# Two-layer transformer forward pass with sparse, then differential attention, and MLPs

A Trainium2 kernel in Tile, and a series of changes to it. Each change is traced through the code, then its result is given.

The kernel carries 256 tokens of width 2048 through two layers, with three-branch sparse attention in the first, differential attention in the second, and an MLP after each. Operands are split into a rounded high part and a low remainder in F32R, and `mm3` adds three products of the parts in PSUM. Weights stream by the SP queue through the "raw", "wh" and "wl" slots. `manual_schedule` makes PE and SP run in the order in which the code emits their instructions, and a task heap on an emission clock slips attention heads between projection matmuls at each `tick()`, limited by the counters `s_q`, `s_s`, `s_p` and `s_o`. Tracked dependencies on tiles, and the slots of each tag, order the other engines.

## The inputs

The reference program's inputs, by name, type and shape:

~~~text
x: float32 [1, 256, 2048]
attn_norm_g: float32 [2, 2048]
mlp_norm_g: float32 [2, 2048]
final_norm_g: float32 [2048]
nsa_w_in: float32 [1, 2048, 5168]
nsa_cmp_pos: float32 [1, 2, 32, 128]
nsa_cmp_w1: float32 [1, 2, 4096, 512]
nsa_cmp_w2: float32 [1, 2, 512, 128]
nsa_w_out: float32 [1, 2048, 2048]
kv_norm_g: float32 [2048]
kv_w_shared: float32 [2048, 1024]
diff_w_q: float32 [1, 2048, 2048]
diff_lambda: float32 [1, 4, 64]
diff_subln_g: float32 [1, 128]
diff_w_out: float32 [1, 2048, 2048]
mlp_w_up: float32 [2, 2048, 8192]
mlp_w_down: float32 [2, 8192, 2048]
~~~

## The kernel

This version passes the check below.

~~~python
import heapq
import math
from contextlib import ExitStack
import concourse.bass as bass
import concourse.tile as tile
from concourse import mybir
from concourse._compat import with_exitstack
F32 = mybir.dt.float32
F32R = mybir.dt.float32r
AF = mybir.ActivationFunctionType
ALU = mybir.AluOpType
AX = mybir.AxisListType
P = 128
S = 256
D = 2048
NH = 16
DFF = 8192
EPS = 1e-6
NEG = -3.0e38
FLOOR = -1.0e38
WAIT_A = (2.0, 12.5, 4.0, 1.5, 7.0)
WAIT_B = (1.0, 8.5, 5.0, 5.5, 9.0, 7.0)
LAMBDA_INIT = 0.8 - 0.6 * math.exp(-0.3 * 1)
@with_exitstack
def kernel_body(
    ctx: ExitStack,
    tc: tile.TileContext,
    x_in: bass.AP,
    attn_norm_g: bass.AP,
    mlp_norm_g: bass.AP,
    final_norm_g: bass.AP,
    nsa_w_in: bass.AP,
    nsa_cmp_pos: bass.AP,
    nsa_cmp_w1: bass.AP,
    nsa_cmp_w2: bass.AP,
    nsa_w_out: bass.AP,
    kv_norm_g: bass.AP,
    kv_w_shared: bass.AP,
    diff_w_q: bass.AP,
    diff_lambda: bass.AP,
    diff_subln_g: bass.AP,
    diff_w_out: bass.AP,
    mlp_w_up: bass.AP,
    mlp_w_down: bass.AP,
    consts: bass.AP,
    out: bass.AP,
):
    nc = tc.nc
    cp = ctx.enter_context(tc.tile_pool(name="cp", bufs=1))
    sm = ctx.enter_context(tc.tile_pool(name="sm", bufs=2))
    sb = ctx.enter_context(tc.tile_pool(name="sb", bufs=2))
    pp = ctx.enter_context(tc.tile_pool(name="pp", bufs=2, space=bass.MemoryType.PSUM))
    uid = [0]
    def name(s):
        uid[0] += 1
        return f"{s}_{uid[0]}"
    BUFS = dict(raw=4, wh=4, wl=4, big=4, kv=4, q=3, qth=2, qtl=2, sa=2, sbt=2,
                psh=1, psl=1, pwh=1, pwl=1,
                ss=2, rs=2, rb=1, nrs=1, mx=3, den=3, sq=2)
    SMALL = ("ss", "rs", "nrs", "mx", "den", "sq")
    def T(shape, tag, dt=F32):
        return (sm if tag in SMALL else sb).tile(shape, dt, tag=tag, name=name(tag), bufs=BUFS[tag])
    PB = dict(acc=4, tp=4)
    def PT(tag):
        return pp.tile([P, 512], F32, tag=tag, name=name(tag), bufs=PB[tag])
    clock = [0.0]
    tasks = []
    seq = [0]
    class Task:
        def __init__(self, gen):
            self.gen = gen
            self.done = False
    def put(task, delay):
        seq[0] += 1
        heapq.heappush(tasks, (clock[0] + delay, seq[0], task))
    def spawn(gen, delay=0.0):
        task = Task(gen)
        put(task, delay)
        return task
    def step():
        _, _, task = heapq.heappop(tasks)
        try:
            put(task, next(task.gen))
        except StopIteration:
            task.done = True
    def tick():
        if tasks and tasks[0][0] <= clock[0]:
            step()
    def drain(*todo):
        for task in todo:
            while not task.done:
                clock[0] = max(clock[0], tasks[0][0])
                step()
    class Slots:
        def __init__(self, n):
            self.n = n
        def take(self):
            while self.n == 0:
                yield 0.3
            self.n -= 1
        def give(self):
            self.n += 1
    s_q, s_s, s_p, s_o = Slots(2), Slots(2), Slots(1), Slots(1)
    def mm(o, l, r, start, stop, shared=False):
        nc.tensor.matmul(o, lhsT=l, rhs=r, start=start, stop=stop, skip_group_check=shared)
        clock[0] += max(o.shape[-1], 256) / 2400.0
    def transpose(o, i, idn):
        nc.tensor.transpose(o, i, idn)
        clock[0] += 0.11
    def mm3(o, lh, ll, rh, rl, start, stop):
        mm(o, lh, rh, start, False)
        mm(o, lh, rl, False, False)
        mm(o, ll, rh, False, stop)
    def split(h, l, src, scale=None):
        if scale is None:
            nc.scalar.activation(h, src, AF.Copy)
            nc.vector.tensor_tensor(l, src, h.bitcast(F32), ALU.subtract)
        else:
            nc.scalar.activation(h, src, AF.Copy, scale=scale)
            nc.vector.scalar_tensor_tensor(l, src, scale, h.bitcast(F32), ALU.mult, ALU.subtract)
    ctx.enter_context(tc.manual_schedule(engines={mybir.EngineType.PE, mybir.EngineType.SP}))
    cst = cp.tile([P, 640], F32, name="cst")
    ident = cst[:, 0:128]
    cmask = cst[:, 128:384]
    vmask = cst[:, 384:448]
    cm2 = cmask.rearrange("p (a q) -> p a q", a=2)
    cosA = cst[:, 448:512].rearrange("p (t r) -> p t r", t=2)
    sinA = cst[:, 512:576].rearrange("p (t r) -> p t r", t=2)
    cosB = cst[:, 576:608].rearrange("p (t r) -> p t r", t=2)
    sinB = cst[:, 608:640].rearrange("p (t r) -> p t r", t=2)
    grow_a = T([32, P], "psh")
    nc.scalar.dma_start(ident, consts[:, 0:128])
    nc.scalar.dma_start(grow_a, attn_norm_g.rearrange("l (k p) -> (l k) p", p=P))
    x = [cp.tile([P, 2, 512], F32, name=f"x{c}") for c in range(4)]
    xv = x_in[0].rearrange("(t p) c -> p t c", p=P)
    grow = T([P, P], "psl")
    nc.vector.memset(grow, 0.0)
    nc.gpsimd.dma_start(grow[0:32, :], mlp_norm_g.rearrange("l (k p) -> (l k) p", p=P))
    nc.gpsimd.dma_start(grow[32:48, :], kv_norm_g.rearrange("(k p) -> k p", p=P))
    nc.gpsimd.dma_start(grow[48:49, :], diff_subln_g)
    nc.gpsimd.dma_start(grow[64:128, :], nsa_cmp_pos[0].rearrange("j l d -> (j l) d"))
    gates = cp.tile([P, 2, 48], F32, name="gates")
    gcol = cp.tile([P, 32], F32, name="gcol")
    gcol2 = cp.tile([P, P], F32, name="gcol2")
    pcol = gcol2[:, 64:128]
    lnh = cp.tile([P, 2], F32, name="lnh")
    nc.gpsimd.memset(lnh, -0.5)
    warm = cp.tile([P, 2], F32, name="warm")
    nc.scalar.activation(warm, lnh, AF.Exp)
    def g_attn(layer, k):
        return gcol[:, layer * 16 + k:layer * 16 + k + 1]
    def g_mlp(layer, k):
        return gcol2[:, layer * 16 + k:layer * 16 + k + 1]
    def g_kv(k):
        return gcol2[:, 32 + k:33 + k]
    plan = []
    def add_units(w, rows, c0):
        for r in rows:
            plan.append(w[r * 512:(r + 1) * 512, c0:c0 + 512])
    win = nsa_w_in[0]
    for c in (4, 5):
        add_units(win, range(4), c * 512)
    order_c = [(6, 0, 0), (7, 0, 4), (8, 1, 0), (9, 1, 4)]
    for c, j, u0 in order_c:
        for u in range(4):
            add_units(win, [u], c * 512)
            add_units(nsa_cmp_w1[0, j], [u0 + u], 0)
    for c in range(4):
        add_units(win, range(4), c * 512)
    def out_order():
        return ([(0, 0), (1, 0), (0, 1), (1, 1), (2, 0), (2, 1), (3, 0), (3, 1)] + [(2, 2), (3, 2), (0, 2), (1, 2)]
                + [(c, 3) for c in range(4)])
    OUT_FIRST = {(c, 0) for c in range(4)} | {(c, 2) for c in range(4)} | {(2, 3), (3, 3)}
    OUT_LAST = {(c, 1) for c in range(4)} | {(2, 2), (3, 2)} | {(c, 3) for c in range(4)}
    for c, g in out_order():
        add_units(nsa_w_out[0], [g], c * 512)
    def down_order(last):
        if not last:
            return [(c, u) for c in range(4) for u in range(4)]
        return ([(c, u) for c in range(2) for u in range(4)] + [(c, u) for c in (2, 3) for u in range(3)]
                + [(2, 3), (3, 3)])
    def mlp_plan(layer):
        for G in range(4):
            for c in range(4):
                add_units(mlp_w_up[layer], range(4), G * 2048 + c * 512)
            for c, u in down_order(layer == 1 and G == 3):
                add_units(mlp_w_down[layer], [4 * G + u], c * 512)
    mlp_plan(0)
    for c in range(2):
        add_units(kv_w_shared, range(4), c * 512)
    for c in range(4):
        add_units(diff_w_q[0], range(4), c * 512)
    for c, g in out_order():
        add_units(diff_w_out[0], [g], c * 512)
    mlp_plan(1)
    raws = {}
    units = {}
    pos = dict(raw=0, split=0, use=0)
    def issue_raw():
        i = pos["raw"]
        if i >= len(plan):
            return
        pos["raw"] += 1
        hv = []
        for hf in range(2):
            r = T([P, 2, 512], "raw")
            src = plan[i][hf * 256:(hf + 1) * 256].rearrange("(k p) c -> p k c", p=P)
            if i == 0:
                for k in range(2):
                    nc.sync.dma_start(r[:, k, :], src[:, k, :])
                    if hf == k == 0:
                        nc.sync.dma_start(x[0][:, :, 256:512], xv[:, :, 256:512])
            else:
                nc.sync.dma_start(r, src)
            hv.append(r)
        raws[i] = hv
    def issue_split():
        i = pos["split"]
        if i >= len(plan):
            return
        pos["split"] += 1
        us = []
        for r in raws.pop(i):
            h = T([P, 2, 512], "wh", F32R)
            l = T([P, 2, 512], "wl", F32R)
            if i == 0:
                for k in range(2):
                    split(h[:, k, :], l[:, k, :], r[:, k, :])
            else:
                split(h, l, r)
            us.append((h, l))
        units[i] = us
    def advance():
        with tc.high_priority():
            while pos["raw"] < min(len(plan), pos["use"] + 4):
                issue_raw()
            while pos["split"] < min(len(plan), pos["use"] + 2):
                issue_split()
    def next_unit():
        advance()
        i = pos["use"]
        pos["use"] += 1
        return units.pop(i)
    def unit_mm(us, ps, lhs, start, stop, ts_=(0, 1)):
        for kk in range(4):
            wh, wl = us[kk // 2]
            h, l = lhs(kk)
            for t in ts_:
                ts = slice(t * P, (t + 1) * P)
                mm3(ps[t], h[:, ts], l[:, ts], wh[:, kk % 2, :], wl[:, kk % 2, :],
                    start and kk == 0, stop and kk == 3)
                tick()
    def new_stats():
        return T([P, 2, 4], "ss"), T([P, 2], "rs")
    def stat_tile(ss, c, t):
        junk = T([P, 512], "sa")
        nc.scalar.activation(junk, x[c][:, t, :], AF.Square, accum_out=ss[:, t, c:c + 1])
    def stat_chunk(ss, c):
        for t in range(2):
            stat_tile(ss, c, t)
    def finish_stats(ss, rs):
        nc.vector.tensor_reduce(rs, ss, AX.X, ALU.add)
        nc.vector.tensor_scalar(rs, rs, 1.0 / D, EPS, ALU.mult, ALU.add)
        nc.gpsimd.tensor_tensor(rs, rs, lnh[:, 0:rs.shape[1]], ALU.pow)
    def xt_chunk(c, sets):
        for pr in range(2):
            if pr:
                yield 0.8
            tp = PT("tp")
            for kk in range(2):
                k = pr * 2 + kk
                for t in range(2):
                    transpose(tp[:, kk * 256 + t * P:kk * 256 + (t + 1) * P],
                                        x[c][:, t, k * P:(k + 1) * P], ident)
            for gf, xt in sets:
                for kk in range(2):
                    k = c * 4 + pr * 2 + kk
                    split(xt[k // 8][:, k % 8, 0, :], xt[k // 8][:, k % 8, 1, :],
                          tp[:, kk * 256:(kk + 1) * 256], gf(k))
    def new_xt(early=False):
        if early:
            ts = [T([P, 4224], "big", F32R) for _ in range(2)]
            return [t[:, 120:4216].rearrange("p (k s q) -> p k s q", k=8, s=2) for t in ts]
        return [T([P, 8, 2, S], "big", F32R) for _ in range(2)]
    def rope(dst, src, n, rot, ct, stb):
        h = rot // 2
        sv = src.rearrange("p t (n d) -> p t n d", n=n)
        dv = dst.rearrange("p t (n d) -> p t n d", n=n)
        b = T([P, 2, n, rot], "rb")
        for t in range(2):
            nc.gpsimd.tensor_tensor(b[:, t, :, 0:h], sv[:, t, :, h:rot],
                                    stb[:, t, None, 0:h].to_broadcast([P, n, h]), ALU.mult)
            nc.gpsimd.tensor_tensor(b[:, t, :, h:rot], sv[:, t, :, 0:h],
                                    stb[:, t, None, h:rot].to_broadcast([P, n, h]), ALU.mult)
        rv = dv[:, :, :, 0:rot]
        nc.gpsimd.tensor_tensor(rv, sv[:, :, :, 0:rot], ct[:, :, None, :].to_broadcast([P, 2, n, rot]), ALU.mult)
        nc.gpsimd.tensor_tensor(rv, rv, b, ALU.add)
    def evac_tok(ps, rs):
        o = T([P, 2, 512], "q")
        for t in range(2):
            nc.scalar.activation(o[:, t, :], ps[t], AF.Copy, scale=rs[:, t:t + 1])
        return o
    def transpose_k(src, th, tl):
        for pr in range(2):
            if pr:
                yield 0.8
            tp = PT("tp")
            for hh in range(2):
                for t in range(2):
                    h = pr * 2 + hh
                    transpose(tp[:, hh * 256 + t * P:hh * 256 + (t + 1) * P],
                              src[:, t, h * P:(h + 1) * P], ident)
            hs = slice(2 * pr, 2 * pr + 2)
            split(th[:, hs], tl[:, hs], tp.rearrange("p (h t q) -> p h t q", h=2, t=2))
    def split_v(ps, rs, vh, vl):
        for t in range(2):
            split(vh[:, t, :], vl[:, t, :], ps[t], rs[:, t:t + 1])
    def new_kv(*shape):
        return T([P, *shape], "kv", F32R)
    idle = T([P, 512], "q", F32R)
    nc.vector.memset(idle.bitcast(F32), 0.0)
    tp = PT("tp")
    for i in range(8):
        nc.tensor.matmul(tp, lhsT=idle[:, 0:128], rhs=idle, start=i == 0, stop=i == 7)
    with tc.high_priority():
        for c in range(4):
            if c == 0:
                nc.sync.dma_start(x[0][:, :, 0:256], xv[:, :, 0:256])
            else:
                nc.sync.dma_start(x[c], xv[:, :, c * 512:(c + 1) * 512])
            if c < 2:
                issue_raw()
    tp = PT("tp")
    transpose(tp[:, 0:32], grow_a, ident[0:32, 0:32])
    nc.vector.tensor_copy(gcol, tp[:, 0:32])
    gsub = cp.tile([P, 1], F32, name="gsub")
    def late_columns():
        tp = PT("tp")
        transpose(tp[:, 0:128], grow, ident)
        nc.vector.tensor_copy(gcol2, tp[:, 0:128])
        nc.vector.tensor_scalar(gsub, gcol2[:, 48:49], 1.0 - LAMBDA_INIT, None, ALU.mult)
        yield 0.0
    ss, rs = new_stats()
    xt = new_xt()
    xts = [spawn(xt_chunk(c, [(lambda k: g_attn(0, k), xt)]), 5.5 * c - 2.0) for c in range(4)]
    with tc.high_priority():
        drain(xts[0])
    nc.gpsimd.tensor_copy(ss.rearrange("p t c -> p (t c)"), xt[0][:, 3, 1, 0:8].bitcast(F32))
    nrs = T([P, 2], "nrs")
    spawn(late_columns(), 10.0)
    gw = T([P, 16, 48], "q")
    def xlhs(h, l, base):
        return lambda kk: (h[:, base + kk, :], l[:, base + kk, :])
    def xtlhs(xt, base):
        return lambda kk: (xt[(base + kk) // 8][:, (base + kk) % 8, 0, :], xt[(base + kk) // 8][:, (base + kk) % 8, 1, :])
    def proj(xt, between=None, before=None):
        ps = [PT("acc"), PT("acc")]
        for u in range(4):
            if before is not None:
                drain(before[u])
                tick()
            unit_mm(next_unit(), ps, xtlhs(xt, 4 * u), u == 0, u == 3)
            if between is not None:
                between(u)
        return ps
    def make_X(tok, X, j):
        yield 2.0
        ya = [T([P, 16, 4, 15], "q") for _ in range(2)]
        for pr in range(2):
            if pr:
                yield 1.5
            tp = PT("tp")
            for hh in range(2):
                for t in range(2):
                    h = pr * 2 + hh
                    transpose(tp[:, hh * 256 + t * P:hh * 256 + (t + 1) * P],
                                        tok[:, t, h * P:(h + 1) * P], ident)
            tv = tp.rearrange("p (h q) -> p h q", h=2)
            for a in range(2):
                src = tv[:, :, 16 * a:16 * a + 240].rearrange("p h (n b) -> p b h n", b=16)
                pb = pcol[:, j * 32 + 16 * a:j * 32 + 16 * a + 16]
                nc.vector.tensor_tensor(ya[a][:, :, 2 * pr:2 * pr + 2, :], src,
                                        pb[:, :, None, None].to_broadcast([P, 16, 2, 15]), ALU.add)
        for a in range(2):
            split(X[:, 16 * a:16 * a + 16, 0:60], X[:, 16 * a:16 * a + 16, 60:120],
                  ya[a].rearrange("p b h n -> p b (h n)"))
    def load_tables():
        nc.sync.dma_start(cst[:, 128:640], consts[:, 128:640])
        yield 0.0
    def load_gw():
        nc.sync.dma_start(gw, win[:, 5120:5168].rearrange("(k p) c -> p k c", p=P))
        yield 0.0
    spawn(load_gw(), 8.0)
    spawn(load_tables(), 30.0)
    X, tX = [], []
    for j in range(2):
        ps = proj(xt, before=None if j else xts)
        if j == 0:
            for c in range(4):
                stat_chunk(ss, c)
            finish_stats(ss, rs)
            nc.vector.tensor_scalar(nrs, rs, -1.0, None, ALU.mult)
        tok = evac_tok(ps, rs)
        X.append(T([P, 32, 120], "big", F32R))
        tX.append(spawn(make_X(tok, X[j], j)))
    gwp = [T([P, 8, 96], tag, F32R) for tag in ("wh", "wl")]
    for i in range(2):
        split(gwp[i][:, :, 0:48], gwp[i][:, :, 48:96], gw[:, 8 * i:8 * i + 8, :])
    def make_gates():
        ps = PT("tp")
        for k in range(16):
            w = gwp[k // 8][:, k % 8, :]
            mm(ps[0:96, 0:256], w, xt[k // 8][:, k % 8, 0, :], k == 0, False)
            mm(ps[0:96, 0:256], w, xt[k // 8][:, k % 8, 1, :], False, k == 15)
        z = T([96, 256], "psh")
        nc.scalar.activation(z, ps[0:96, 0:256], AF.Copy)
        yield 1.0
        tp = PT("tp")
        for t in range(2):
            transpose(tp[:, t * 96:(t + 1) * 96], z[:, t * P:(t + 1) * P], ident[0:96, 0:96])
        tv = tp[:, 0:192].rearrange("p (t c) -> p t c", t=2)
        nc.scalar.activation(gates, tv[:, :, 48:96], AF.Copy)
        nc.vector.tensor_tensor(gates, gates, tv[:, :, 0:48], ALU.add)
        for t in range(2):
            nc.scalar.activation(gates[:, t, :], gates[:, t, :], AF.Exp, scale=nrs[:, t:t + 1])
        nc.vector.tensor_scalar(gates, gates, 1.0, None, ALU.add)
        nc.vector.reciprocal(gates, gates)
    tG = spawn(make_gates())
    drain(tG)
    w2t = T([P, 2, 4, P], "q")
    w2 = [w2t[:, j] for j in range(2)]
    for j in range(2):
        nc.gpsimd.dma_start(w2[j], nsa_cmp_w2[0, j].rearrange("(k p) d -> p k d", p=P))
    kch = cp.tile([P, P], F32R, name="kch")
    kcl = cp.tile([P, P], F32R, name="kcl")
    vch = cp.tile([P, 4, P], F32R, name="vch")
    vcl = cp.tile([P, 4, P], F32R, name="vcl")
    def cmp_units(j, cps, first):
        def f(u):
            drain(tX[j])
            us = next_unit()
            for kk in range(4):
                l = first * 4 + u * 4 + kk
                wh, wl = us[kk // 2]
                mm(cps[0:120, :], X[j][:, l, :], wh[:, kk % 2, :], l == 0, False)
                mm(cps[0:120, :], X[j][:, l, :], wl[:, kk % 2, :], False, l == 31)
                tick()
        return f
    def compress_tail(cps, j):
        hs = T([120, 512], "sa")
        nc.scalar.activation(hs, cps[0:120, :], AF.Copy)
        yield 1.5
        tp = PT("tp")
        for k in range(4):
            transpose(tp[:, k * 120:(k + 1) * 120], hs[:, k * P:(k + 1) * P],
                                ident[0:120, 0:120])
        tv = tp[:, 0:480].rearrange("p (k c) -> p k c", k=4)
        u = T([P, 4, 60], "pwh")
        v = T([P, 4, 60], "pwl")
        nc.scalar.activation(v, tv[:, :, 60:120], AF.Copy)
        nc.vector.tensor_tensor(u, tv[:, :, 0:60], v, ALU.add)
        nc.gpsimd.tensor_tensor(v, u, u, ALU.mult)
        nc.vector.tensor_scalar(v, v, 0.044715, 1.0, ALU.mult, ALU.add)
        nc.gpsimd.tensor_tensor(v, v, u, ALU.mult)
        nc.scalar.activation(v, v, AF.Tanh, scale=math.sqrt(2.0 / math.pi))
        nc.vector.tensor_scalar(v, v, 1.0, None, ALU.add)
        gel = T([P, 4, 4, 32], "psh")
        nc.vector.memset(gel, 0.0)
        nc.gpsimd.tensor_tensor(gel.rearrange("p k h n -> p (k h) n")[:, :, 0:15],
                                u.rearrange("p k (h n) -> p (k h) n", n=15),
                                v.rearrange("p k (h n) -> p (k h) n", n=15), ALU.mult)
        gvs = []
        if j == 1:
            for h, tag in enumerate(("sa", "sa", "psl", "pwh")):
                gv = T([P, 4, 4, 32], tag)
                nc.gpsimd.tensor_copy(gv, gel[:, :, h, None, :].to_broadcast([P, 4, 4, 32]))
                gvs.append(gv)
        yield 10.0 if j == 0 else 16.0
        if j == 0:
            tp = PT("tp")
            for k in range(4):
                mm(tp[:, 0:128], w2[0][:, k, :], gel[:, k].rearrange("p h n -> p (h n)"), k == 0, k == 3)
            split(kch, kcl, tp[:, 0:128], half)
        else:
            tp = PT("tp")
            for h in range(4):
                gv = gvs[h]
                for k in range(4):
                    mm(tp[:, h * P:(h + 1) * P], gv[:, k].rearrange("p r n -> p (r n)"),
                       w2[1][:, k, :], k == 0, k == 3)
            split(vch.rearrange("p h d -> p (h d)"), vcl.rearrange("p h d -> p (h d)"), tp, half)
    half = cp.tile([P, 1], F32, name="half")
    nc.gpsimd.memset(half, 0.5)
    def project_k(ps, th, tl):
        t_ = evac_tok(ps, rs)
        rope(t_, t_, 4, 32, cosA, sinA)
        yield 6.0
        yield from transpose_k(t_, th, tl)
    ready = []
    kkh, kkl = new_kv(4, 4, P), new_kv(4, 4, P)
    vvh, vvl = new_kv(2, 2, 512), new_kv(2, 2, 512)
    for j in range(2):
        cps = PT("acc")
        ps = proj(xt, cmp_units(j, cps, 0))
        ready.append(spawn(project_k(ps, kkh[:, :, j::2, :], kkl[:, :, j::2, :])))
        tick()
        ps = proj(xt, cmp_units(j, cps, 4))
        split_v(ps, rs, vvh[:, j], vvl[:, j])
        ready.append(spawn(compress_tail(cps, j)))
        tick()
    oth, otl = T([P, 16, 256], "big", F32R), T([P, 16, 256], "big", F32R)
    scA = 128 ** -0.5
    def nsa_head(hd, qr, qo):
        g, i = hd // 4, hd % 4
        yield from s_q.take()
        tp = PT("tp")
        for s_, src in ((0, qr), (2, qo)):
            for t in range(2):
                transpose(tp[:, (s_ + t) * P:(s_ + t + 1) * P], src[:, t, i * P:(i + 1) * P], ident)
        qh = T([P, 4, P], "qth", F32R)
        ql = T([P, 4, P], "qtl", F32R)
        split(qh.rearrange("p a q -> p (a q)"), ql.rearrange("p a q -> p (a q)"), tp)
        yield WAIT_A[0]
        yield from s_s.take()
        A = PT("tp")
        mm3(A, qh[:, 3, :], ql[:, 3, :], kkh[:, g], kkl[:, g], True, True)
        B = PT("tp")
        mm3(B[:, 0:256], qh[:, 2, :], ql[:, 2, :], kkh[:, g, 0:2], kkl[:, g, 0:2], True, True)
        n = slice(g * 32, (g + 1) * 32)
        mm3(B[:, 256:288], qh[:, 0, :], ql[:, 0, :], kch[:, n], kcl[:, n], True, True)
        mm3(B[:, 288:320], qh[:, 1, :], ql[:, 1, :], kch[:, n], kcl[:, n], True, True)
        s_q.give()
        sA = T([P, 512], "sa")
        sB = T([P, 320], "sbt")
        mx = T([P, 6], "mx")
        den = T([P, 6], "den")
        sv = sA.rearrange("p (a q) -> p a q", a=4)
        Av = A.rearrange("p (a q) -> p a q", a=4)
        spec = [
            (1, sB[:, 0:128], B[:, 0:128], cmask[:, 128:256], 1),
            (2, sB[:, 128:256], B[:, 128:256], cmask[:, 128:256], 2),
            (0, sB[:, 256:288], B[:, 256:288], vmask[:, 0:32], 0),
            (3, sB[:, 288:320], B[:, 288:320], vmask[:, 32:64], 0),
            (4, sv[:, 0::2, :], Av[:, 0::2, :], cm2, 1),
            (5, sv[:, 1::2, :], Av[:, 1::2, :], cm2, 2),
        ]
        for ix, so, si, mk, _ in spec:
            nc.vector.tensor_tensor_reduce(so, si, mk, 1.0, FLOOR, ALU.add, ALU.max, mx[:, ix:ix + 1])
        nc.vector.tensor_scalar(mx, mx, -scA, None, ALU.mult)
        for ix, so, si, mk, _ in spec:
            nc.scalar.activation(so, so, AF.Exp, bias=mx[:, ix:ix + 1], scale=scA, accum_out=den[:, ix:ix + 1])
        nc.vector.tensor_scalar(den, den, 1e-30, None, ALU.max)
        nc.vector.reciprocal(den, den)
        dv = den.rearrange("p (t b) -> p t b", t=2)
        nc.vector.tensor_tensor(dv, dv, gates[:, :, hd * 3:hd * 3 + 3], ALU.mult)
        for ix, so, si, mk, _ in spec:
            nc.vector.tensor_scalar(so, so, den[:, ix:ix + 1], None, ALU.mult)
        yield WAIT_A[1]
        yield from s_p.take()
        pts = []
        for br, srcs in enumerate((
            (sB[:, 0:128], sA[:, 0:128], sB[:, 160:288], sB[:, 192:320]),
            (sB[:, 128:256], sA[:, 128:256], sA[:, 384:512], sA[:, 256:384]),
        )):
            tp = PT("tp")
            for s_, src in enumerate(srcs):
                transpose(tp[:, s_ * P:(s_ + 1) * P], src, ident)
            ph = T([P, 512], ("psh", "pwh")[br], F32R)
            pl = T([P, 512], ("psl", "pwl")[br], F32R)
            split(ph, pl, tp)
            pts.append((ph, pl))
        s_s.give()
        yield WAIT_A[2]
        o = PT("tp")
        ds = slice(g * P, (g + 1) * P)
        cr = slice(96, 128)
        (ph, pl), (wph, wpl) = pts
        mm3(o[:, 0:256], vvh[:, 0, 0, ds], vvl[:, 0, 0, ds], ph[:, 0:256], pl[:, 0:256], True, False)
        mm3(o[:, 0:256], vch[cr, g, :], vcl[cr, g, :], ph[cr, 256:512], pl[cr, 256:512], False, False)
        mm3(o[:, 0:256], vvh[:, 1, 0, ds], vvl[:, 1, 0, ds], wph[:, 0:256], wpl[:, 0:256], False, False)
        mm3(o[:, 128:256], vvh[:, 1, 1, ds], vvl[:, 1, 1, ds], wph[:, 256:384], wpl[:, 256:384], False, False)
        mm3(o[:, 128:256], vvh[:, 0, 1, ds], vvl[:, 0, 1, ds], wph[:, 384:512], wpl[:, 384:512], False, True)
        s_p.give()
        split(oth[:, hd, :], otl[:, hd, :], o[:, 0:256])
    line = []
    def heads(fn, g, space, *args):
        while len(line) < 4 * g:
            yield 0.5
        for i in range(4):
            line.append(spawn(fn(g * 4 + i, *args)))
            yield space
    for g in range(4):
        ps = proj(xt)
        qr = evac_tok(ps, rs)
        qo = T([P, 2, 512], "q")
        for t in range(2):
            nc.scalar.activation(qo[:, t].rearrange("p (n d) -> p n d", d=128)[:, :, 32:128],
                                 ps[t].rearrange("p (n d) -> p n d", d=128)[:, :, 32:128],
                                 AF.Copy, scale=rs[:, t:t + 1])
        rope(qo, qr, 4, 32, cosA, sinA)
        if g == 0:
            drain(*ready)
        spawn(heads(nsa_head, g, WAIT_A[3], qr, qo), WAIT_A[4])
    def out_proj(oth, otl, sets, ss):
        done = []
        pss = {}
        for c, g in out_order():
            while len(line) < 4 * g + 4:
                clock[0] = max(clock[0], tasks[0][0])
                step()
            drain(*line[4 * g:4 * g + 4])
            if (c, g) in OUT_FIRST:
                pss[c] = [PT("acc"), PT("acc")]
            ps = pss[c]
            unit_mm(next_unit(), ps, xlhs(oth, otl, 4 * g), (c, g) in OUT_FIRST, (c, g) in OUT_LAST)
            if (c, g) in OUT_LAST:
                for t in range(2):
                    nc.vector.tensor_tensor(x[c][:, t, :], x[c][:, t, :], ps[t], ALU.add)
            if g == 3:
                done.append(spawn(xt_chunk(c, sets()), 3.5))
                stat_chunk(ss, c)
        line.clear()
        return done
    def up_unit(us, ps, xt, k0):
        for pair in range(2):
            for kk in range(4):
                wh, wl = us[kk // 2]
                k = k0 + kk
                both = xt[k // 8][:, k % 8].rearrange("p s q -> p (s q)")
                for b in (2 * pair, 2 * pair + 1):
                    bs = slice(b * P, (b + 1) * P)
                    mm(ps[b], wh[:, kk % 2, bs], both, k == 0, False)
                    mm(ps[b][:, 0:S], wl[:, kk % 2, bs], both[:, 0:S], False, k == 15)
                tick()
    def mlp(layer, xt, rs, last_hook, before):
        r2 = T([P, 2], "nrs")
        nc.vector.tensor_tensor(r2, rs, rs, ALU.mult)
        for G in range(4):
            hid = []
            for c in range(4):
                ps = [PT("acc" if c % 2 == 0 else "tp") for _ in range(4)]
                for u in range(4):
                    if G == 0 and c == 0:
                        drain(before[u])
                        tick()
                    up_unit(next_unit(), ps, xt, 4 * u)
                r = T([P, 4, S], "q")
                h = new_kv(2, 4, S)
                for b in range(4):
                    nc.scalar.activation(r[:, b, :], ps[b][:, S:2 * S], AF.Copy)
                    nc.vector.tensor_tensor(r[:, b, :], r[:, b, :], ps[b][:, 0:S], ALU.add)
                    nc.vector.scalar_tensor_tensor(r[:, b, :], r[:, b, :], 0.0, r[:, b, :], ALU.max, ALU.mult)
                    split(h[:, 0, b, :], h[:, 1, b, :], r[:, b, :])
                hid.append(h)
            def residual(c, t):
                nc.vector.scalar_tensor_tensor(x[c][:, t, :], pss[c][t], r2[:, t:t + 1], x[c][:, t, :],
                                               ALU.mult, ALU.add)
            pss = {}
            final = layer == 1 and G == 3
            kept = {}
            for c, u in down_order(final):
                if u == 0:
                    tag = "tp" if c >= 2 and G < 3 else "acc"
                    pss[c] = [PT(tag), PT(tag)]
                lhs = xlhs(hid[u][:, 0], hid[u][:, 1], 0)
                if final and c >= 2 and u == 3:
                    kept[c] = (next_unit(), lhs)
                    continue
                unit_mm(next_unit(), pss[c], lhs, u == 0, u == 3)
                if u == 3:
                    for t in range(2):
                        residual(c, t)
                    if G == 3:
                        last_hook(c)
            if final:
                for t in range(2):
                    for c in (2, 3):
                        unit_mm(kept[c][0], pss[c], kept[c][1], False, True, (t,))
                        residual(c, t)
                        stat_tile(ssf, c, t)
                    finish_tile(t)
    ss, rs2 = new_stats()
    box = {}
    def sets_mlp(layer):
        def f():
            if "xt" not in box:
                box["xt"] = new_xt(True)
            return [(lambda k: g_mlp(layer, k), box["xt"])]
        return f
    done = out_proj(oth, otl, sets_mlp(0), ss)
    finish_stats(ss, rs2)
    mxt = box.pop("xt")
    ssd, rsd = new_stats()
    def hook0(c):
        if "kv" not in box:
            box["kv"] = new_xt()
            box["dq"] = new_xt()
        xts.append(spawn(xt_chunk(c, [(g_kv, box["kv"]), (lambda k: g_attn(1, k), box["dq"])]), 3.5))
        stat_chunk(ssd, c)
    xts = []
    mlp(0, mxt, rs2, hook0, done)
    finish_stats(ssd, rsd)
    lamt = T([P, 256], "sbt")
    nc.gpsimd.dma_start(lamt, diff_lambda.rearrange("b f d -> b (f d)").to_broadcast([P, 256]))
    lv = lamt.rearrange("p (a b d) -> p a b d", a=2, b=2)
    lp = T([P, 2, 64], "pwl")
    nc.vector.tensor_tensor(lp, lv[:, :, 0, :], lv[:, :, 1, :], ALU.mult)
    lam2 = cp.tile([P, 2], F32, name="lam2")
    nlam = cp.tile([P, 1], F32, name="nlam")
    nc.vector.tensor_reduce(lam2, lp, AX.X, ALU.add)
    nc.scalar.activation(lam2, lam2, AF.Exp)
    nc.vector.tensor_tensor(nlam, lam2[:, 1:2], lam2[:, 0:1], ALU.subtract)
    nc.vector.tensor_scalar(nlam, nlam, -LAMBDA_INIT, None, ALU.add)
    kxt, dxt = box.pop("kv"), box.pop("dq")
    ps = proj(kxt, before=xts)
    t_ = evac_tok(ps, rsd)
    rope(t_, t_, 8, 16, cosB, sinB)
    dkh, dkl, dv = new_kv(4, 4, P), new_kv(4, 4, P), new_kv(2, 4, 2, P)
    for d in (dkh, dkl):
        for cc in range(2):
            r = slice(64 - cc * 64, 128 - cc * 64)
            nc.gpsimd.memset(d[r, :, cc::2, :].bitcast(F32), 0.0)
    def diff_keys():
        for pr in range(2):
            if pr:
                yield 0.8
            tp = PT("tp")
            for hh in range(2):
                for t in range(2):
                    h = pr * 2 + hh
                    transpose(tp[:, hh * 256 + t * P:hh * 256 + (t + 1) * P],
                              t_[:, t, h * P:(h + 1) * P], ident)
            hs = slice(2 * pr, 2 * pr + 2)
            tv = tp.rearrange("p (h t q) -> p h t q", h=2, t=2)
            for cc in range(2):
                r = slice(cc * 64, cc * 64 + 64)
                split(dkh[r, hs, cc::2, :], dkl[r, hs, cc::2, :], tv[r])
    ready = [spawn(diff_keys(), 6.0)]
    ps = proj(kxt)
    for t in range(2):
        split(dv[:, t, :, 0, :], dv[:, t, :, 1, :], ps[t].rearrange("p (g d) -> p g d", g=4), rsd[:, t:t + 1])
    oth, otl = T([P, 16, 256], "big", F32R), T([P, 16, 256], "big", F32R)
    scB = 64 ** -0.5
    def diff_head(hd, qr):
        g, i = hd // 4, hd % 4
        yield from s_q.take()
        tp = PT("tp")
        for t in range(2):
            transpose(tp[:, t * P:(t + 1) * P], qr[:, t, i * P:(i + 1) * P], ident)
        qh = T([P, 2, P], "qth", F32R)
        ql = T([P, 2, P], "qtl", F32R)
        split(qh.rearrange("p a q -> p (a q)"), ql.rearrange("p a q -> p (a q)"), tp[:, 0:256])
        yield WAIT_B[0]
        yield from s_s.take()
        A, B = PT("tp"), PT("tp")
        mm3(A, qh[:, 1, :], ql[:, 1, :], dkh[:, g], dkl[:, g], True, True)
        mm3(B[:, 0:256], qh[:, 0, :], ql[:, 0, :], dkh[:, g, 0:2], dkl[:, g, 0:2], True, True)
        s_q.give()
        sA, sB = T([P, 4, P], "sa"), T([P, 2, P], "sbt")
        Av, Bv = A.rearrange("p (a q) -> p a q", a=4), B[:, 0:256].rearrange("p (a q) -> p a q", a=2)
        mx = T([P, 4], "mx")
        den = T([P, 4], "den")
        spec = [
            (2, sA[:, 0::2], Av[:, 0::2], cm2),
            (3, sA[:, 1::2], Av[:, 1::2], cm2),
            (0, sB[:, 0], Bv[:, 0], cm2[:, 1]),
            (1, sB[:, 1], Bv[:, 1], cm2[:, 1]),
        ]
        for ix, so, si, mk in spec:
            nc.vector.tensor_tensor_reduce(so, si, mk, 1.0, FLOOR, ALU.add, ALU.max, mx[:, ix:ix + 1])
        nc.vector.tensor_scalar(mx, mx, -scB, None, ALU.mult)
        for ix, so, si, mk in spec:
            nc.scalar.activation(so, so, AF.Exp, bias=mx[:, ix:ix + 1], scale=scB, accum_out=den[:, ix:ix + 1])
        nc.vector.tensor_scalar(den, den, 1e-30, None, ALU.max)
        nc.vector.reciprocal(den, den)
        dn = den.rearrange("p (t c) -> p t c", c=2)
        nc.vector.tensor_scalar(dn[:, :, 1], dn[:, :, 1], nlam, None, ALU.mult)
        for e0, e1, t in ((sA[:, 0::2], sA[:, 1::2], 1), (sB[:, 0], sB[:, 1], 0)):
            nc.vector.tensor_scalar(e1, e1, den[:, t * 2 + 1:t * 2 + 2], None, ALU.mult)
            nc.vector.scalar_tensor_tensor(e0, e0, den[:, t * 2:t * 2 + 1], e1, ALU.mult, ALU.add)
        yield WAIT_B[1]
        yield from s_p.take()
        tp = PT("tp")
        for s_, src in enumerate((sB[:, 0], sA[:, 0], sA[:, 2])):
            transpose(tp[:, s_ * P:(s_ + 1) * P], src, ident)
        ph = T([P, 384], "psh", F32R)
        pl = T([P, 384], "psl", F32R)
        split(ph, pl, tp[:, 0:384])
        s_s.give()
        yield WAIT_B[2]
        yield from s_o.take()
        o = PT("tp")
        for t, blocks in ((0, ((0, 0),)), (1, ((1, 0), (2, 1)))):
            for n, (s_, kt) in enumerate(blocks):
                a = slice(s_ * P, (s_ + 1) * P)
                mm(o[:, t * 256:t * 256 + 256], ph[:, a], dv[:, kt, g].rearrange("p s d -> p (s d)"), n == 0, False)
                mm(o[:, t * 256:t * 256 + P], pl[:, a], dv[:, kt, g, 0, :], False, n == len(blocks) - 1)
        s_p.give()
        ov_ = o.rearrange("p (t s d) -> p t s d", t=2, s=2)
        sq = T([P, 2], "sq")
        junk = T([P, 2, P], "pwh")
        ob = T([P, 2, P], "pwl")
        nc.scalar.activation(ob, ov_[:, :, 1, :], AF.Copy)
        nc.vector.tensor_tensor(ob, ob, ov_[:, :, 0, :], ALU.add)
        for t in range(2):
            nc.scalar.activation(junk[:, t, :], ob[:, t, :], AF.Square, accum_out=sq[:, t:t + 1])
        nc.vector.tensor_scalar(sq, sq, 1.0 / 128, EPS, ALU.mult, ALU.add)
        nc.gpsimd.tensor_tensor(sq, sq, lnh, ALU.pow)
        for t in range(2):
            nc.vector.tensor_scalar(ob[:, t, :], ob[:, t, :], sq[:, t:t + 1], None, ALU.mult)
        yield WAIT_B[3]
        tp = PT("tp")
        for t in range(2):
            transpose(tp[:, t * P:(t + 1) * P], ob[:, t, :], ident)
        s_o.give()
        split(oth[:, hd, :], otl[:, hd, :], tp[:, 0:256], gsub)
    for g in range(4):
        ps = proj(dxt)
        qr = evac_tok(ps, rsd)
        rope(qr, qr, 8, 16, cosB, sinB)
        if g == 0:
            drain(*ready)
        spawn(heads(diff_head, g, WAIT_B[4], qr), WAIT_B[5])
    ss, rs3 = new_stats()
    done = out_proj(oth, otl, sets_mlp(1), ss)
    finish_stats(ss, rs3)
    mxt = box.pop("xt")
    ssf, rsf = new_stats()
    fg = T([P, D], "big")
    nc.gpsimd.dma_start(fg, final_norm_g.rearrange("(o c) -> o c", o=1).to_broadcast([P, D]))
    xg = T([P, 2, D], "big")
    ov = out[0].rearrange("(t p) c -> t p c", p=P)
    def hookf(c):
        cs = slice(c * 512, (c + 1) * 512)
        stat_chunk(ssf, c)
        for t in range(2):
            nc.gpsimd.tensor_tensor(xg[:, t, cs], x[c][:, t, :], fg[:, cs], ALU.mult)
    def finish_tile(t):
        r = rsf[:, t:t + 1]
        finish_stats(ssf[:, t:t + 1, :], r)
        for c in range(2):
            cs = slice(c * 512, (c + 1) * 512)
            nc.scalar.activation(xg[:, t, cs], xg[:, t, cs], AF.Copy, scale=r)
        nc.sync.dma_start(ov[t, :, 0:1024], xg[:, t, 0:1024])
        for c in (2, 3):
            cs = slice(c * 512, (c + 1) * 512)
            nc.vector.scalar_tensor_tensor(xg[:, t, cs], x[c][:, t, :], r, fg[:, cs], ALU.mult, ALU.mult)
        nc.sync.dma_start(ov[t, :, 1024:2048], xg[:, t, 1024:2048])
    mlp(1, mxt, rs3, hookf, done)
_INS = ['x', 'attn_norm_g', 'mlp_norm_g', 'final_norm_g', 'nsa_w_in', 'nsa_cmp_pos', 'nsa_cmp_w1',
        'nsa_cmp_w2', 'nsa_w_out', 'kv_norm_g', 'kv_w_shared', 'diff_w_q', 'diff_lambda',
        'diff_subln_g', 'diff_w_out', 'mlp_w_up', 'mlp_w_down']
_OUTS = [((1, 256, 2048), 'float32')]
def _consts():
    import numpy as np
    c = np.zeros((128, 640), np.float32)
    p = np.arange(128)
    c[:, 0:128] = np.eye(128, dtype=np.float32)
    c[:, 256:384] = np.where(p[None, :] <= p[:, None], 0.0, NEG)
    n = np.arange(32)
    for t in range(2):
        ok = (n[None, :] < 15) & (16 * n[None, :] + 31 <= (t * 128 + p)[:, None])
        c[:, 384 + 32 * t:416 + 32 * t] = np.where(ok, 0.0, NEG)
    def tables(head_dim, o):
        rot = head_dim // 4
        h = rot // 2
        e = (np.arange(0, rot, 2, dtype=np.float32) / np.float32(rot)).astype(np.float32)
        inv = (np.float32(1.0) / np.power(np.float32(500000.0), e)).astype(np.float32)
        ang = np.arange(S, dtype=np.float32)[:, None] * inv[None, :]
        cos, sin = np.cos(ang).astype(np.float32), np.sin(ang).astype(np.float32)
        for t in range(2):
            r = slice(t * 128, (t + 1) * 128)
            c[:, o + t * rot:o + t * rot + h] = cos[r]
            c[:, o + t * rot + h:o + (t + 1) * rot] = cos[r]
            b = o + 2 * rot + t * rot
            c[:, b:b + h] = -sin[r]
            c[:, b + h:b + rot] = sin[r]
    tables(128, 448)
    tables(64, 576)
    return c
def kernel(**inputs):
    import numpy as _np
    import concourse.bacc as _bacc
    import concourse.tile as _tile
    from concourse import mybir as _mybir
    from concourse.bass_utils import run_bass_kernel_spmd as _run
    nc = _bacc.Bacc("TRN2", target_bir_lowering=False, num_devices=1)
    arrays, args = {}, []
    given = {name: _np.ascontiguousarray(inputs[name]) for name in _INS}
    given["consts"] = _consts()
    for name, a in given.items():
        arrays[f"in_{name}_dram"] = a
        args.append(nc.dram_tensor(f"in_{name}_dram", a.shape, _mybir.dt.from_np(a.dtype), kind="ExternalInput").ap())
    for i, (shape, dtype) in enumerate(_OUTS):
        dt = _mybir.dt.from_np(_np.dtype(dtype))
        args.append(nc.dram_tensor(f"out_{i}_dram", shape, dt, kind="ExternalOutput").ap())
    with _tile.TileContext(nc) as tc:
        kernel_body(tc, *args)
    r = _run(nc, [arrays], core_ids=[0])
    got = tuple(r.results[0][f"out_{i}_dram"] for i in range(len(_OUTS)))
    return got[0]
~~~

## The check

Each version is built for the chip and then run in the instruction-level simulator with its race detector on. The run must end, and the outputs must be finite and agree with the reference within bounds. A version can fail by a data race (a PSUM bank conflict among them), a semaphore race, a deadlock, NaN or inf, wrong values, a read of memory that it has not written, or a refusal by the build. The simulator fills memory that was never written with NaN and refuses most reads of bytes that still belong to an earlier tile. Tile gives a tile its slot at its first write; tiles of one tag take their slots in the order in which the code first writes them, while other ready work may be reordered; a deadlock over slots is found when the kernel is built.

## Change 1, to the kernel above

~~~diff
--- before.py
+++ after.py
@@ -494,7 +494,7 @@
     def project_k(ps, th, tl):
         t_ = evac_tok(ps, rs)
         rope(t_, t_, 4, 32, cosA, sinA)
-        yield 6.0
+        yield 9.0
         yield from transpose_k(t_, th, tl)
     ready = []
     kkh, kkl = new_kv(4, 4, P), new_kv(4, 4, P)
~~~

The change lengthens the pause in project_k between rope and transpose_k from 6.0 to 9.0 on the emission clock. Two things are to be checked: whether every reader of an earlier "q" tile can still run before qr and qo need its slot, and whether all of kkh and kkl is written by instructions emitted ahead of the first nsa_head that reads them.

The "q" tag has three slots. From `w2t` on, its tiles are first written in the order `w2t`, `t_` for j = 0 and j = 1, then `qr` and `qo` of each group. The last readers of `t_` are the transposes in `transpose_k`. The `proj` emitted after each `project_k` adds 5.12 per unit in `unit_mm` and 1.71 in `cmp_units`, 27.3 on the clock with 48 ticks, and 9.0 plus 0.8 ends inside it. Both `t_` slots are therefore released in PE order ahead of `qr` and `qo` of g = 0, and `drain(*ready)` emits the last reads of `w2t` before g = 1. Stepping the heap from there, at 0.64 per tick, heads 3, 7 and 11, each the last of its group, emit their query transposes at ticks 20, 27 and 28 of the 32 in the `proj` of g = 1, 2 and 3. Each precedes the `qo` that takes the slot.

`transpose_k` writes head pairs 0:2 and 2:4 of `kkh[:, :, j::2, :]` and of `kkl` for both j, which is every block. Both tasks are in `ready`, and `drain(*ready)` stands before `spawn(heads(nsa_head, ...` for g = 0.

Verdict: it passes the check.

Result: the version passed the check.

## Change 2, to the kernel above

~~~diff
--- before.py
+++ after.py
@@ -531,7 +531,8 @@
         mm3(B[:, 288:320], qh[:, 1, :], ql[:, 1, :], kch[:, n], kcl[:, n], True, True)
         s_q.give()
         sA = T([P, 512], "sa")
-        sB = T([P, 320], "sbt")
+        sB = T([P, 576], "sbt")
+        sc = sB[:, 256:512].rearrange("p (t r n) -> p t r n", t=2, r=4)
         mx = T([P, 6], "mx")
         den = T([P, 6], "den")
         sv = sA.rearrange("p (a q) -> p a q", a=4)
@@ -539,8 +540,8 @@
         spec = [
             (1, sB[:, 0:128], B[:, 0:128], cmask[:, 128:256], 1),
             (2, sB[:, 128:256], B[:, 128:256], cmask[:, 128:256], 2),
-            (0, sB[:, 256:288], B[:, 256:288], vmask[:, 0:32], 0),
-            (3, sB[:, 288:320], B[:, 288:320], vmask[:, 32:64], 0),
+            (0, sB[:, 512:544], B[:, 256:288], vmask[:, 0:32], 0),
+            (3, sB[:, 544:576], B[:, 288:320], vmask[:, 32:64], 0),
             (4, sv[:, 0::2, :], Av[:, 0::2, :], cm2, 1),
             (5, sv[:, 1::2, :], Av[:, 1::2, :], cm2, 2),
         ]
~~~

The change widens sB in nsa_head to 576 columns, defines a view sc over columns 256:512, and moves the compressed-branch scores to columns 512:576. Two things are to be checked: whether the two "sbt" slots at the new width fit in SBUF beside the other pools, and whether every sB column that the transposes in srcs read has been written by the same head.

Pool `sb` reserves, per partition, the slots of each tag at its widest tile. In KiB, "raw", "wh" and "wl" take 16 each, "big" takes 4 × 16.5 because of `T([P, 4224], "big", F32R)`, "kv" 32, "q" 12, "qth", "qtl" and "sa" 4 each, the four probability tags 8 and "rb" 1, which is 179. `T([P, 576], "sbt")` makes the remaining tag 2 × 2.25, so the pool asks for 183.5. In `cp`, the four `x` tiles take 16, `cst` 2.5, `vch` and `vcl` 4, `kch` and `kcl` 1, and `gcol2`, `gates` and `gcol` 1, which is 24.5.

The Trainium skill's page "SBUF — State Buffer" leaves about 208 KiB: 224 less 16 of DMA scratch. The two sums already use 208, and `lnh`, `warm`, `gsub`, `half`, `lam2`, `nlam` and all of `sm` still need bytes. The pool cannot be placed.

The transposes of `sB[:, 160:288]` and `sB[:, 192:320]` read columns 256:320, which `spec` no longer writes. That second fault needs a running kernel, and placement comes first, at build.

Verdict: the build refuses it.

Result: the version was refused by the build.

~~~text
ValueError: Not enough space for pool "sb" with 183.5 kb per partition, max_allocated=0 in MemoryType.SB. There was 182.75 kb per partition left
  Pool allocated at kernel.py:51
  line 899, in kernel: kernel_body(tc, *args)
~~~

## Change 3, on top of change 1

~~~diff
--- before.py
+++ after.py
@@ -18,7 +18,7 @@
 EPS = 1e-6
 NEG = -3.0e38
 FLOOR = -1.0e38
-WAIT_A = (2.0, 12.5, 4.0, 1.5, 7.0)
+WAIT_A = (3.0, 12.5, 5.0, 1.5, 7.0)
 WAIT_B = (1.0, 8.5, 5.0, 5.5, 9.0, 7.0)
 LAMBDA_INIT = 0.8 - 0.6 * math.exp(-0.3 * 1)
 @with_exitstack
@@ -425,6 +425,8 @@
             nc.scalar.activation(gates[:, t, :], gates[:, t, :], AF.Exp, scale=nrs[:, t:t + 1])
         nc.vector.tensor_scalar(gates, gates, 1.0, None, ALU.add)
         nc.vector.reciprocal(gates, gates)
+        gc = gates.rearrange("p t (h b) -> p t h b", b=3)[:, :, :, 0]
+        nc.vector.tensor_scalar(gc, gc, 4.0, None, ALU.mult)
     tG = spawn(make_gates())
     drain(tG)
     w2t = T([P, 2, 4, P], "q")
@@ -433,8 +435,7 @@
         nc.gpsimd.dma_start(w2[j], nsa_cmp_w2[0, j].rearrange("(k p) d -> p k d", p=P))
     kch = cp.tile([P, P], F32R, name="kch")
     kcl = cp.tile([P, P], F32R, name="kcl")
-    vch = cp.tile([P, 4, P], F32R, name="vch")
-    vcl = cp.tile([P, 4, P], F32R, name="vcl")
+    vcs = cp.tile([P, 4, P], F32R, name="vcs")
     def cmp_units(j, cps, first):
         def f(u):
             drain(tX[j])
@@ -449,7 +450,7 @@
     def compress_tail(cps, j):
         hs = T([120, 512], "sa")
         nc.scalar.activation(hs, cps[0:120, :], AF.Copy)
-        yield 1.5
+        yield 4.0
         tp = PT("tp")
         for k in range(4):
             transpose(tp[:, k * 120:(k + 1) * 120], hs[:, k * P:(k + 1) * P],
@@ -488,7 +489,10 @@
                 for k in range(4):
                     mm(tp[:, h * P:(h + 1) * P], gv[:, k].rearrange("p r n -> p (r n)"),
                        w2[1][:, k, :], k == 0, k == 3)
-            split(vch.rearrange("p h d -> p (h d)"), vcl.rearrange("p h d -> p (h d)"), tp, half)
+            vf = vcs.rearrange("p h d -> p (h d)")
+            nc.scalar.activation(vf, tp, AF.Copy, scale=half)
+            for r in (slice(32, 64), slice(96, 128)):
+                nc.vector.scalar_tensor_tensor(vf[r], tp[r], half[r], vf[r].bitcast(F32), ALU.mult, ALU.subtract)
     half = cp.tile([P, 1], F32, name="half")
     nc.gpsimd.memset(half, 0.5)
     def project_k(ps, th, tl):
@@ -531,7 +535,8 @@
         mm3(B[:, 288:320], qh[:, 1, :], ql[:, 1, :], kch[:, n], kcl[:, n], True, True)
         s_q.give()
         sA = T([P, 512], "sa")
-        sB = T([P, 320], "sbt")
+        sB = T([P, 576], "sbt")
+        sc = sB[:, 256:512].rearrange("p (t r n) -> p t r n", t=2, r=4)
         mx = T([P, 6], "mx")
         den = T([P, 6], "den")
         sv = sA.rearrange("p (a q) -> p a q", a=4)
@@ -539,27 +544,33 @@
         spec = [
             (1, sB[:, 0:128], B[:, 0:128], cmask[:, 128:256], 1),
             (2, sB[:, 128:256], B[:, 128:256], cmask[:, 128:256], 2),
-            (0, sB[:, 256:288], B[:, 256:288], vmask[:, 0:32], 0),
-            (3, sB[:, 288:320], B[:, 288:320], vmask[:, 32:64], 0),
+            (0, sB[:, 512:544], B[:, 256:288], vmask[:, 0:32], 0),
+            (3, sB[:, 544:576], B[:, 288:320], vmask[:, 32:64], 0),
             (4, sv[:, 0::2, :], Av[:, 0::2, :], cm2, 1),
             (5, sv[:, 1::2, :], Av[:, 1::2, :], cm2, 2),
         ]
         for ix, so, si, mk, _ in spec:
             nc.vector.tensor_tensor_reduce(so, si, mk, 1.0, FLOOR, ALU.add, ALU.max, mx[:, ix:ix + 1])
         nc.vector.tensor_scalar(mx, mx, -scA, None, ALU.mult)
-        for ix, so, si, mk, _ in spec:
-            nc.scalar.activation(so, so, AF.Exp, bias=mx[:, ix:ix + 1], scale=scA, accum_out=den[:, ix:ix + 1])
+        es = []
+        for ix, so, si, mk, br in spec:
+            if br == 0:
+                so, eo = so[:, None, :].to_broadcast([P, 4, 32]), sc[:, ix // 3]
+            else:
+                eo = so
+            es.append((ix, eo))
+            nc.scalar.activation(eo, so, AF.Exp, bias=mx[:, ix:ix + 1], scale=scA, accum_out=den[:, ix:ix + 1])
         nc.vector.tensor_scalar(den, den, 1e-30, None, ALU.max)
         nc.vector.reciprocal(den, den)
         dv = den.rearrange("p (t b) -> p t b", t=2)
         nc.vector.tensor_tensor(dv, dv, gates[:, :, hd * 3:hd * 3 + 3], ALU.mult)
-        for ix, so, si, mk, _ in spec:
-            nc.vector.tensor_scalar(so, so, den[:, ix:ix + 1], None, ALU.mult)
+        for ix, eo in es:
+            nc.vector.tensor_scalar(eo, eo, den[:, ix:ix + 1], None, ALU.mult)
         yield WAIT_A[1]
         yield from s_p.take()
         pts = []
         for br, srcs in enumerate((
-            (sB[:, 0:128], sA[:, 0:128], sB[:, 160:288], sB[:, 192:320]),
+            (sB[:, 0:128], sA[:, 0:128], sB[:, 256:384], sB[:, 384:512]),
             (sB[:, 128:256], sA[:, 128:256], sA[:, 384:512], sA[:, 256:384]),
         )):
             tp = PT("tp")
@@ -567,16 +578,21 @@
                 transpose(tp[:, s_ * P:(s_ + 1) * P], src, ident)
             ph = T([P, 512], ("psh", "pwh")[br], F32R)
             pl = T([P, 512], ("psl", "pwl")[br], F32R)
-            split(ph, pl, tp)
+            if br == 0:
+                nc.scalar.activation(ph, tp, AF.Copy)
+                nc.vector.tensor_tensor(pl[:, 0:256], tp[:, 0:256], ph[:, 0:256].bitcast(F32), ALU.subtract)
+                lo = ph[64:128, 256:512]
+                nc.vector.tensor_tensor(lo, tp[64:128, 256:512], lo.bitcast(F32), ALU.subtract)
+            else:
+                split(ph, pl, tp)
             pts.append((ph, pl))
         s_s.give()
         yield WAIT_A[2]
         o = PT("tp")
         ds = slice(g * P, (g + 1) * P)
-        cr = slice(96, 128)
         (ph, pl), (wph, wpl) = pts
         mm3(o[:, 0:256], vvh[:, 0, 0, ds], vvl[:, 0, 0, ds], ph[:, 0:256], pl[:, 0:256], True, False)
-        mm3(o[:, 0:256], vch[cr, g, :], vcl[cr, g, :], ph[cr, 256:512], pl[cr, 256:512], False, False)
+        mm(o[:, 0:256], vcs[:, g, :], ph[:, 256:512], False, False)
         mm3(o[:, 0:256], vvh[:, 1, 0, ds], vvl[:, 1, 0, ds], wph[:, 0:256], wpl[:, 0:256], False, False)
         mm3(o[:, 128:256], vvh[:, 1, 1, ds], vvl[:, 1, 1, ds], wph[:, 256:384], wpl[:, 256:384], False, False)
         mm3(o[:, 128:256], vvh[:, 0, 1, ds], vvl[:, 0, 1, ds], wph[:, 384:512], wpl[:, 384:512], False, True)
~~~

The change replicates the compressed probabilities four times in sc, packs high and low parts by row group into vcs and ph for one matmul, scales the compressed gates by 4.0, and lengthens three waits. Two things are to be checked: whether the row-group products sum to the full compressed term, and whether the 4.0 in gates matches the copies that accum_out counts in den.

`nc.scalar.activation(vf, tp, AF.Copy, scale=half)` puts the rounded value into all four 32-row groups of `vcs`, and the loop over `slice(32, 64)` and `slice(96, 128)` turns groups 1 and 3 into low parts. The Exp fills all of `sc`, so `ph[:, 256:512]` holds four transposed copies, and `lo` makes groups 2 and 3 low. Contracting 128 rows adds vh·ph, vl·ph, vh·pl and vl·pl, which is (vh + vl)(ph + pl).

For `br == 0` the Exp reads `so` broadcast to `[P, 4, 32]`, so `accum_out` adds 128 elements and `den` at ix 0 and 3 is four times the sum. `gc` selects b = 0 of `gates`, the column multiplied into those same entries, so 4.0 cancels.

The longer waits move emission only. Stepping the heap at 0.64 per tick, heads 3 and 7 emit the last query transposes of their groups at ticks 21 and 32 of the `proj` of g = 1 and 2, ahead of each `qo` that needs the slot. In the `proj` of g = 3 head 11 takes `s_q` at tick 29, ahead of head 10, whose query transposes come at tick 7 of the first unit of `out_proj`. That unit uses the two "acc" slots that g = 3 does not hold, so `qo` of g = 3 can wait for head 10 without stopping the PE before those transposes. One `vcs` in place of `vch` and `vcl` frees the 2 KiB that "sbt" gains.

Verdict: it passes the check.

Result: the version passed the check.

## Change 4, to the kernel above

~~~diff
--- before.py
+++ after.py
@@ -804,7 +804,7 @@
         nc.vector.tensor_tensor(ob, ob, ov_[:, :, 0, :], ALU.add)
         for t in range(2):
             nc.scalar.activation(junk[:, t, :], ob[:, t, :], AF.Square, accum_out=sq[:, t:t + 1])
-        nc.vector.tensor_scalar(sq, sq, 1.0 / 128, EPS, ALU.mult, ALU.add)
+        nc.gpsimd.tensor_scalar(sq, sq, 1.0 / 128, EPS, ALU.mult, ALU.add)
         nc.gpsimd.tensor_tensor(sq, sq, lnh, ALU.pow)
         for t in range(2):
             nc.vector.tensor_scalar(ob[:, t, :], ob[:, t, :], sq[:, t:t + 1], None, ALU.mult)
@@ -838,14 +838,14 @@
     def finish_tile(t):
         r = rsf[:, t:t + 1]
         finish_stats(ssf[:, t:t + 1, :], r)
-        for c in range(2):
+        for c in (0, 2, 1, 3):
             cs = slice(c * 512, (c + 1) * 512)
-            nc.scalar.activation(xg[:, t, cs], xg[:, t, cs], AF.Copy, scale=r)
-        nc.sync.dma_start(ov[t, :, 0:1024], xg[:, t, 0:1024])
-        for c in (2, 3):
-            cs = slice(c * 512, (c + 1) * 512)
-            nc.vector.scalar_tensor_tensor(xg[:, t, cs], x[c][:, t, :], r, fg[:, cs], ALU.mult, ALU.mult)
-        nc.sync.dma_start(ov[t, :, 1024:2048], xg[:, t, 1024:2048])
+            if c < 2:
+                nc.scalar.activation(xg[:, t, cs], xg[:, t, cs], AF.Copy, scale=r)
+                nc.scalar.dma_start(ov[t, :, cs], xg[:, t, cs])
+            else:
+                nc.vector.scalar_tensor_tensor(xg[:, t, cs], x[c][:, t, :], r, fg[:, cs], ALU.mult, ALU.mult)
+                nc.sync.dma_start(ov[t, :, cs], xg[:, t, cs])
     mlp(1, mxt, rs3, hookf, done)
 _INS = ['x', 'attn_norm_g', 'mlp_norm_g', 'final_norm_g', 'nsa_w_in', 'nsa_cmp_pos', 'nsa_cmp_w1',
         'nsa_cmp_w2', 'nsa_w_out', 'kv_norm_g', 'kv_w_shared', 'diff_w_q', 'diff_lambda',
~~~

The change computes the mean and EPS step on sq in diff_head with nc.gpsimd.tensor_scalar, and has finish_tile scale and store each 512-column chunk separately on two queues. Two things are to be checked: whether the four chunks cover every column of ov once with the right scaling, and whether sq holds the same values when pow and the ob scaling read it.

The tuple `(0, 2, 1, 3)` gives `cs` the ranges 0:512, 1024:1536, 512:1024 and 1536:2048. They are disjoint, they add up to 2048 columns, and each pass of the loop issues one store. For c = 0 and 1, `hookf` has left x times `fg` in `xg`, and the activation multiplies by `r`. For c = 2 and 3 the DVE writes x times `r` times `fg`. `finish_stats` completes `r` before the loop, from `ssf` columns 0 and 1 filled by `hookf` and columns 2 and 3 filled by `stat_tile`. Every store reads the slice its own branch has just written, through a tracked dependency, and the two queues write different bytes of `ov`.

The moved line keeps its operands: `sq` times 1/128 plus `EPS`, in place. `sq` belongs to pool `sm` in SBUF, which GpSimd can reach. The chain on that one tile is the two `accum_out` writes, then `tensor_scalar`, then `pow`, then the two `ob` scalings, each step after the first a read of the bytes written before. The values read by `pow` and `ob` are unchanged, and PE emission is the same.

Verdict: it passes the check.

Result: the version passed the check.

## Change 5, on top of change 4

~~~diff
--- before.py
+++ after.py
@@ -18,7 +18,7 @@
 EPS = 1e-6
 NEG = -3.0e38
 FLOOR = -1.0e38
-WAIT_A = (2.0, 12.5, 4.0, 1.5, 7.0)
+WAIT_A = (3.0, 12.5, 5.0, 1.5, 7.0)
 WAIT_B = (1.0, 8.5, 5.0, 5.5, 9.0, 7.0)
 LAMBDA_INIT = 0.8 - 0.6 * math.exp(-0.3 * 1)
 @with_exitstack
@@ -425,6 +425,8 @@
             nc.scalar.activation(gates[:, t, :], gates[:, t, :], AF.Exp, scale=nrs[:, t:t + 1])
         nc.vector.tensor_scalar(gates, gates, 1.0, None, ALU.add)
         nc.vector.reciprocal(gates, gates)
+        gc = gates.rearrange("p t (h b) -> p t h b", b=3)[:, :, :, 0]
+        nc.vector.tensor_scalar(gc, gc, 4.0, None, ALU.mult)
     tG = spawn(make_gates())
     drain(tG)
     w2t = T([P, 2, 4, P], "q")
@@ -433,8 +435,7 @@
         nc.gpsimd.dma_start(w2[j], nsa_cmp_w2[0, j].rearrange("(k p) d -> p k d", p=P))
     kch = cp.tile([P, P], F32R, name="kch")
     kcl = cp.tile([P, P], F32R, name="kcl")
-    vch = cp.tile([P, 4, P], F32R, name="vch")
-    vcl = cp.tile([P, 4, P], F32R, name="vcl")
+    vcs = cp.tile([P, 4, P], F32R, name="vcs")
     def cmp_units(j, cps, first):
         def f(u):
             drain(tX[j])
@@ -449,7 +450,7 @@
     def compress_tail(cps, j):
         hs = T([120, 512], "sa")
         nc.scalar.activation(hs, cps[0:120, :], AF.Copy)
-        yield 1.5
+        yield 4.0
         tp = PT("tp")
         for k in range(4):
             transpose(tp[:, k * 120:(k + 1) * 120], hs[:, k * P:(k + 1) * P],
@@ -488,13 +489,16 @@
                 for k in range(4):
                     mm(tp[:, h * P:(h + 1) * P], gv[:, k].rearrange("p r n -> p (r n)"),
                        w2[1][:, k, :], k == 0, k == 3)
-            split(vch.rearrange("p h d -> p (h d)"), vcl.rearrange("p h d -> p (h d)"), tp, half)
+            vf = vcs.rearrange("p h d -> p (h d)")
+            nc.scalar.activation(vf, tp, AF.Copy, scale=half)
+            for r in (slice(32, 64), slice(96, 128)):
+                nc.vector.scalar_tensor_tensor(vf[r], tp[r], half[r], vf[r].bitcast(F32), ALU.mult, ALU.subtract)
     half = cp.tile([P, 1], F32, name="half")
     nc.gpsimd.memset(half, 0.5)
     def project_k(ps, th, tl):
         t_ = evac_tok(ps, rs)
         rope(t_, t_, 4, 32, cosA, sinA)
-        yield 6.0
+        yield 9.0
         yield from transpose_k(t_, th, tl)
     ready = []
     kkh, kkl = new_kv(4, 4, P), new_kv(4, 4, P)
@@ -531,7 +535,8 @@
         mm3(B[:, 288:320], qh[:, 1, :], ql[:, 1, :], kch[:, n], kcl[:, n], True, True)
         s_q.give()
         sA = T([P, 512], "sa")
-        sB = T([P, 320], "sbt")
+        sB = T([P, 576], "sbt")
+        sc = sB[:, 256:512].rearrange("p (t r n) -> p t r n", t=2, r=4)
         mx = T([P, 6], "mx")
         den = T([P, 6], "den")
         sv = sA.rearrange("p (a q) -> p a q", a=4)
@@ -559,7 +564,7 @@
         yield from s_p.take()
         pts = []
         for br, srcs in enumerate((
-            (sB[:, 0:128], sA[:, 0:128], sB[:, 160:288], sB[:, 192:320]),
+            (sB[:, 0:128], sA[:, 0:128], sB[:, 256:384], sB[:, 384:512]),
             (sB[:, 128:256], sA[:, 128:256], sA[:, 384:512], sA[:, 256:384]),
         )):
             tp = PT("tp")
@@ -567,16 +572,21 @@
                 transpose(tp[:, s_ * P:(s_ + 1) * P], src, ident)
             ph = T([P, 512], ("psh", "pwh")[br], F32R)
             pl = T([P, 512], ("psl", "pwl")[br], F32R)
-            split(ph, pl, tp)
+            if br == 0:
+                nc.scalar.activation(ph, tp, AF.Copy)
+                nc.vector.tensor_tensor(pl[:, 0:256], tp[:, 0:256], ph[:, 0:256].bitcast(F32), ALU.subtract)
+                lo = ph[64:128, 256:512]
+                nc.vector.tensor_tensor(lo, tp[64:128, 256:512], lo.bitcast(F32), ALU.subtract)
+            else:
+                split(ph, pl, tp)
             pts.append((ph, pl))
         s_s.give()
         yield WAIT_A[2]
         o = PT("tp")
         ds = slice(g * P, (g + 1) * P)
-        cr = slice(96, 128)
         (ph, pl), (wph, wpl) = pts
         mm3(o[:, 0:256], vvh[:, 0, 0, ds], vvl[:, 0, 0, ds], ph[:, 0:256], pl[:, 0:256], True, False)
-        mm3(o[:, 0:256], vch[cr, g, :], vcl[cr, g, :], ph[cr, 256:512], pl[cr, 256:512], False, False)
+        mm(o[:, 0:256], vcs[:, g, :], ph[:, 256:512], False, False)
         mm3(o[:, 0:256], vvh[:, 1, 0, ds], vvl[:, 1, 0, ds], wph[:, 0:256], wpl[:, 0:256], False, False)
         mm3(o[:, 128:256], vvh[:, 1, 1, ds], vvl[:, 1, 1, ds], wph[:, 256:384], wpl[:, 256:384], False, False)
         mm3(o[:, 128:256], vvh[:, 0, 1, ds], vvl[:, 0, 1, ds], wph[:, 384:512], wpl[:, 384:512], False, True)
~~~

The change packs compressed values and probabilities into vcs and ph for one matmul, widens sB, moves the compressed transposes to columns 256:512, scales the compressed gates by 4.0, and lengthens four waits. Two things are to be checked: whether the Exp loop over spec fills every sB column those transposes read, and whether den carries the factor that 4.0 in gates compensates.

`spec` still names `sB[:, 256:288]` and `sB[:, 288:320]` for the compressed scores, and the Exp loop writes each `so` in place. With `sB[:, 0:128]` and `sB[:, 128:256]`, a head writes columns 0:320 of its 576. `sc` is a view of 256:512 through which nothing is written. The first entry of `srcs` now transposes `sB[:, 256:384]` and `sB[:, 384:512]`, so columns 320:512 are read with no writer. Head 0's `sB` is the first tile of "sbt", so those bytes hold the simulator's NaN. A transpose turns columns into rows: `tp[64:128, 256:384]` and all of `tp[:, 384:512]` become NaN at head 0's first probability transposes.

`accum_out` for ix 0 and 3 adds 32 columns once, so `den` carries no factor of four while `gc` is multiplied by 4.0. This second fault scales the compressed branch by a finite four and would show only in the output, whereas the NaN already stands in head 0's PSUM tile. On a chip the same columns would feed whatever bytes lie there into the packed matmul.

Verdict: it produces NaN or inf.

Result: the version produced NaN or inf.

~~~text
NonfiniteError: tp_431_2138 has 24576 nan elements, 37.5%
~~~
